# A change to a kernel

A Trainium2 kernel in raw Bass. Each change is traced through the code before it is run; then its result is given, and at the end why.

## The inputs

From the reference program:

~~~python
D_MODEL = 2048
BATCH = 1
SEQ = 256
DEPTH = 1
N_HEADS = 16
QK_NOPE_DIM = 128
ROPE_DIM = 64
V_HEAD_DIM = 128
Q_LORA_RANK = 512
KV_LORA_RANK = 512
MLA_WIDTH = N_HEADS * V_HEAD_DIM
CONV_WIDTH = D_MODEL
CONV_K = 3
ROPE_THETA = 10000.0
RMS_EPS = 1e-6
BLOCK_Q = 128
IN_SPLIT = [
    Q_LORA_RANK,
    KV_LORA_RANK,
    ROPE_DIM,
    MLA_WIDTH,
    CONV_WIDTH,
    CONV_WIDTH,
    CONV_WIDTH,
    CONV_WIDTH,
    D_MODEL,
    D_MODEL,
]
IN_TOTAL = sum(IN_SPLIT)
CHUNK = 64
N_META = 16
Q_BLOCK = 128
N_BRANCH = 2
BRANCH_WIDTH = D_MODEL // 2
HD_A = 128
H_A = BRANCH_WIDTH // HD_A
KV_A = H_A // 2
ROT_A = HD_A // 4
H_IDX = D_MODEL // 128
D_IDX = 64
ROT_IDX = D_IDX // 4
TOPK_MAX = 256
DK_B = 128
H_B = BRANCH_WIDTH // DK_B
DV_B = BRANCH_WIDTH // H_B
ROPE_THETA_2 = 500000.0
EPS = 1e-6
N_IN = sum(SPLIT_SIZES)
_drawn_inputs = setup_inputs
def setup_inputs(seed=0):
    out = dict(first_inputs(seed))
    for name, value in second_inputs(seed + 1).items():
        if name != "x":
            out[name + "_2"] = value
    return out
def setup_inputs(seed=0):
    import zlib
    import numpy as np
    out = dict(_drawn_inputs(seed))
    spreads = {}
    factors = {'q_a_norm_g': 8.0,
     'kv_a_norm_g': 8.0,
     'post_norm_g': 3.682,
     'hgrn_lb_logits_2': 8.0,
     'norm_g_2': 5.945,
     'q_norm_g_2': 8.0,
     'k_norm_g_2': 8.0,
     'idx_k_norm_g_2': 8.0,
     'hgrn_out_norm_g_2': 8.0}
    for name, (base, spread) in spreads.items():
        noise = np.random.default_rng([zlib.crc32(name.encode()), seed]).standard_normal(out[name].shape)
        drawn = base * np.exp(spread * noise) if base else spread * noise
        out[name] = __import__('jax').numpy.asarray(drawn.astype(out[name].dtype))
    for name, factor in factors.items():
        out[name] = (out[name] * factor).astype(out[name].dtype)
    return out
~~~

## The kernel

This version passes the check below. Parts that the changes do not touch are left out, as marked.

~~~python
from collections import deque
from contextlib import ExitStack
import numpy as np
import concourse.bass as bass
from concourse import mybir
F32 = mybir.dt.float32
F32R = mybir.dt.float32r
I32 = mybir.dt.int32
U8 = mybir.dt.uint8
ALU = mybir.AluOpType
ACT = mybir.ActivationFunctionType
AX = mybir.AxisListType.X
P = 128
D = 2048
KT = D // P
S = 256
NMETA = 16
T = S + NMETA
EPS = 1e-6
NEG = -1e30
H1, DN, RD, DV, LORA = 16, 128, 64, 128, 512
# ... lines 22 to 26 left out
HA, KVA, HI, DI, HB = 8, 4, 16, 64, 8
# ... lines 28 to 34 left out
N_RAW, N_SPLIT, LEAD = 4, 3, 2
CONSTS = {}
# ... lines 37 to 98 left out
    def wait_ge(self, sem, value):
        if sem is not None and self.seen.get(sem.name, 0) < value:
            self.eng.wait_ge(sem, value)
            self.seen[sem.name] = value
# ... lines 103 to 108 left out
        self.kind, self.args, self.of, self.raised = kind, args, of, {}
# ... lines 110 to 115 left out
        self.sem, self.count, self.steps, self.done, self.split, self.used = sem, {}, [], {}, {}, {}
    def add(self, kind, *args, marks="", dma="", **of):
        s = Step(kind, args, of)
        for names, by in ((marks, 1), (dma, 16)):
            for name in names.split():
                self.count[name] = self.count.get(name, 0) + by
                s.raised.setdefault(name, []).append((self.sem(name), self.count[name]))
        self.steps.append(s)
        return s
# ... lines 125 to 127 left out
        self.ring, self.slot, self.after = ring, slot, after
    def ends(self, mark):
        self.ring.ended[self.slot] = mark
# ... lines 131 to 133 left out
    def take(self):
        j = self.turn % len(self.ended)
        self.turn += 1
        after, self.ended[j] = self.ended[j], None
        assert after is not None
        return Use(self, j, after)
# ... lines 140 to 149 left out
COLS = lambda m: slice(m * P, (m + 1) * P)
# ... lines 151 to 197 left out
        p.end = len(units)
    return units
def plan_work(sem):
    plan = Plan(sem)
    add, done = plan.add, plan.done
    ph = phases()
    units = plan.units = units_of(ph)
    banks, side, scratch, heads = Ring(5), Ring(3), Ring(5), Ring(3)
    stats, prob, prob_t, prob_m = Ring(6), Ring(2), Ring(2), Ring(2)
    issued = {"load": 0, "split": 0}
    pending, active, deferred = deque(), [], deque()
    width = [3]
# ... lines 210 to 225 left out
    def pump():
        for job in list(active):
            if next(job, "end") == "end":
                active.remove(job)
        if pending and len(active) < width[0]:
            job = pending.popleft()
# ... lines 232 to 234 left out
    def later(step, tiles=4):
        deferred.append([tiles, step])
# ... lines 237 to 243 left out
    def run(p, evac):
        out, two = {}, len(p.groups[0][2]) > 4
        for i in range(p.first, p.end):
            split_to(i + LEAD)
            u = units[i]
            for m, tile in enumerate(u.tiles):
# ... lines 250 to 261 left out
                    out[m].ends(evac(u.g, m, out[m].slot, s["proj"]))
                elif u.last and m % 2:
                    evac(u.g, m - 1, out[m].slot, s["proj"])
                    out[m].ends(evac(u.g, m, out[m].slot, s["proj"]))
            if not (p.hold and i == p.end - 1):
# ... lines 267 to 286 stand in the diff
    def rope(kind, k, ready, tables, rows=P):
        dup = kind in ("kr", "ki")
        b, s, b2 = side.take(), scratch.take(), None
        st = add("rope", kind, k, marks="rope_rot rope_sin rope_out" + (" rope_dup rope_cos" if dup else ""),
                 bank=b, scratch=s, ready=ready, tables=tables, dup=Use(side, 0, NEVER))
        b.ends(st["rope_sin"])
        s.ends(st["rope_out"])
        if dup:
            b2 = st.of["dup"] = side.take()
            b2.ends(st["rope_cos"])
        done[kind, k] = st["rope_out"]
    def rope_later(kind, k, ready, tables, rest=0):
        yield
        rope(kind, k, ready, tables)
        for _ in range(rest):
# ... lines 302 to 307 left out
    for _ in range(N_RAW - 1):
# ... lines 309 to 318 left out
        b, sc = side.take(), scratch.take() if k else None
# ... lines 320 to 342 left out
        for _ in range(5):
# ... lines 344 to 353 left out
        for which in (1, 0):
# ... lines 355 to 411 left out
    def attention1(h):
        b, p, st = side.take(), prob.take(), stats.take()
# ... lines 414 to 447 left out
    def bgate(j):
# ... lines 449 to 453 left out
    def zconv(j):
# ... lines 455 to 475 left out
    pending.extend(attention1(h) for h in range(H1))
# ... lines 477 to 498 left out
    def silu_times(name, ring, y, free, wait=0):
        def evac(g, m, pb, got):
# ... lines 501 to 510 left out
            if wait:
                later(gate_y, wait)
            else:
                gate_y()
            later(split_y, 7)
            return s["evac"]
        return evac
    run(ph["zmla"], silu_times("zm", heads, "attn", "oc_used"))
    run(ph["gmla"], sigmoid_to("gm", [("attn", H1 - 1)]))
    done["h_used"] = plan.used[ph["gmla"].end - 1]
    def merge(name, gate, other, free):
        def evac(g, m, pb, got):
            k = 4 * g + m
            sc = scratch.take()
            s = add("merge", name, k, marks="evac merged", pb=pb, got=got, scratch=sc, gate=done[gate, k], other=done[other, k])
            sc.ends(s["merged"])
            done[name + "_z"] = s["evac"]
            def split_y():
                done[name, k] = add("merge_split", name, k, marks="op_hi op_lo", y=s["merged"], free=done[free])["op_lo"]
            later(split_y, 7)
            return s["evac"]
# ... lines 532 to 546 stand in the diff
        yield
        sc, sc2 = scratch.take(), scratch.take()
        s = add("meta_scale", marks="meta_prod meta_sq", scratch=sc, scratch2=sc2)
        yield
        s = add("meta_split", marks="op_hi op_lo meta_acc", scratch=sc, scratch2=sc2, prod=s["meta_prod"], sq=s["meta_sq"])
        sc.ends(s["op_lo"])
        sc2.ends(s["meta_acc"])
        done["meta"], done["meta_acc"] = s["op_lo"], s["meta_acc"]
        yield
        yield from factor("rm", [done["meta_acc"]])
    pending.append(meta_operand())
    done["x_again"] = add("load_x_again", dma="ld_xagain")["ld_xagain"]
# ... lines 559 to 606 stand in the diff
        yield
        b, hd = side.take(), heads.take()
        s = add("ki_turn", marks="ki_t wi head_sq", bank=b, head=hd, x=t)
        b.ends(s["wi"])
        done["wi"] = s["wi"]
        yield
        b, r = yield from row_factor("ki", [s["head_sq"]], wait=2, head=hd)
        s = add("ki_norm", marks="normed ki_gain", bank=b, row=r, turned=s["ki_t"])
# ... lines 615 to 619 left out
        pending.extend(index_head(h) for h in range(HI))
    def evac_ki(g, m, pb, got):
        s = add("ki", marks="evac", pb=pb, got=got)
        pending.append(ki_job(s["evac"]))
# ... lines 624 to 629 left out
    def ka_job(k, t):
# ... lines 631 to 633 left out
        b, r = yield from row_factor("ka", [s["head_sq"]], wait=2, head=hd)
# ... lines 635 to 644 left out
    def qa_job(h, t):
        if "q_gain" not in done:
            done["q_gain"] = add("q_gain", marks="q_gain")["q_gain"]
        hd, st = heads.take(), stats.take()
# ... lines 649 to 692 left out
        pending.extend(attention2(h) for h in range(HA))
    attended = [0]
    def attention2(h):
        b, p, st = side.take(), prob.take(), stats.take()
# ... lines 697 to 716 left out
        sc = scratch.take()
# ... lines 718 to 725 left out
        sc = scratch.take()
# ... lines 727 to 730 left out
    def recurrence(pr):
# ... lines 732 to 759 left out
        for j in range(2):
            pending.append(out_norm(2 * pr + j, s["rec_out"]))
    def out_norm(h, o):
        hd = heads.take()
        s = add("o_sq", h, marks="head_sq", head=hd, o=o)
        yield
        b, r = yield from row_factor("on", [s["head_sq"]], head=hd)
        s = add("o_norm", h, marks="o_norm", bank=b, row=r)
        b.ends(s["o_norm"])
        hd.ends(s["o_norm"])
        done["o", h] = s["o_norm"]
    def level_masks():
        for _ in range(10):
            yield
        first_over = [done["x1_kept"], done["x1_acc"], done["h2", KT - 1], done["mg", KT - 1]]
        done["meta_clear"] = add("clear_meta", marks="meta_clear", free=first_over)["meta_clear"]
        clear_halves("ki", first_over)
        done["lvl"] = add("levels", marks="lvl")["lvl"]
    pending.append(level_masks())
    run(ph["qi"], evac_qi)
    run(ph["ki"], evac_ki)
    run(ph["ka"], evac_ka)
    run(ph["va"], token_major("va"))
    run(ph["qa2"], evac_qa2)
    width[0] = 2
# ... lines 785 to 787 left out
    def recurrences():
        while attended[0] < HA:
# ... lines 790 to 806 left out
    run(ph["za"], silu_times("ya", gate_ring, "attn2", "mg_used", wait=2))
# ... lines 808 to 820 left out
        for _ in range(4):
# ... lines 822 to 840 left out
KEYS = (NMETA + P, T)
PART = ((0, KEYS[0]), (KEYS[0], KEYS[0] + KEYS[1]))
# ... lines 843 to 850 left out
class Memory:
# ... lines 852 to 859 left out
        self.arena = sb("arena", [P, 72 * 256])
# ... lines 861 to 863 left out
        self.fac = sb("factor", [P, 3, T])
        self.small = sb("small", [P, 256])
        self.scratch = [sb(f"scratch{i}", [P, T])[:, :] for i in range(5)]
        self.heads = [sb(f"head_factor{i}", [P, T])[:, :] for i in range(3)]
        self.acc_a, self.acc_b = sb("acc_a", [P, S])[:, :], sb("acc_b", [P, S])[:, :]
        psum = [ctx.enter_context(nc.psum_tensor(f"bank{i}", [P, 512], F32))[:, :] for i in range(8)]
        self.proj, self.side = psum[:5], psum[5:]
# ... lines 871 to 881 left out
        self.OUT1, self.GM, self.XR = r(40, 16, KT, S), self.K1, r(24, 16, KT, S)
# ... lines 883 to 890 left out
        self.acc_m, self.rkv_col, self.q_gain = s2[:, 40:56], s2[:, 56:58], s2[:, 58:59]
        self.wiT = small3[:, :]
        self.R, self.RR, self.RQ = self.fac[:, 0, 0:S], self.fac[:, 1, 0:S], self.fac[:, 2, 0:S]
# ... lines 894 to 907 left out
        self.x1_dram = nc.dram_tensor("x1_kept", [P, KT * S], F32, kind="Internal").ap()
# ... lines 909 to 921 left out
    def c(self, name):
        lo, hi = CONSTS[name]
# ... lines 924 to 943 left out
    def rope_of(self, kind, k):
# ... lines 945 to 949 left out
        if kind == "ki":
            return self.KI, c("rot_i"), c("cos_i"), c("sin_i"), c("dup64"), DI
        if kind == "qi":
            return self.QI[:, k, :], c("rot_i1"), c("cos_i")[:, NMETA:T], c("sin_i")[:, NMETA:T], None, P
        if kind == "ka":
            return self.KA[:, k, :], c("rot_a"), c("cos_a"), c("sin_a"), None, P
        return self.QA[:, k, :], c("rot_a"), c("cos_a")[:, NMETA:T], c("sin_a")[:, NMETA:T], None, P
    def halves_of(self, kind):
# ... lines 958 to 979 stand in the diff
    starts = [0] if width < P else list(range(0, width - P + 1, P))
    if width > P and width % P:
        starts.append(width - P)
    return starts, min(width, P)
def sync_engine(nc, m, a, plan, S_):
    sp, dma = Stream(nc.sync, None), nc.sync.dma_start
    rows = lambda ap: ap.rearrange("(k p) -> k p", p=P)
    def load_pre(s):
        sp.wait_ge(*s.of["zero"])
        dma(m.rows_in[ROWS["pre"]:ROWS["pre"] + 16, :], rows(a["pre_norm_g"])).then_inc(S_("ld_pre"), 16)
    def load(s):
# ... lines 991 to 994 left out
        dst = m.raw[:, i % N_RAW, 0:u.size].rearrange("p (k n) -> p k n", k=u.nk)
        dma(dst, src).then_inc(S_(f"raw{i % N_RAW}"), 16)
    def load_con(s):
        dma(m.con[:, P:], a["const_f"][:, P:L0]).then_inc(S_("ld_con"), 16)
    def load_rows(s):
# ... lines 1000 to 1008 left out
        dma(m.x_meta[0:NMETA, :], a["meta_tokens_2"]).then_inc(S_("ld_meta"), 16)
# ... lines 1010 to 1013 left out
    def x1_keep(s):
        sp.wait_ge(*plan.done["x1", KT - 1])
        dma(m.x1_dram, m.XR.rearrange("p k n -> p (k n)")).then_inc(S_("ld_x1kept"), 16)
    def load_late(s):
        sp.wait_ge(*plan.done["mg", KT - 1])
        dma(m.late, a["const_f"][:, L0:CONSTS["late"][1]]).then_inc(S_("ld_late"), 16)
        dma(m.lvl_in, a["const_lvl"]).then_inc(S_("ld_lvl"), 16)
    def load_x1_back(s):
        sp.wait_ge(*plan.done["x1_kept"])
# ... lines 1023 to 1029 left out
    def end(s):
# ... lines 1031 to 1036 left out
def tensor_engine(nc, m, plan, S_):
    pe, done = Stream(nc.tensor, None), plan.done
    turn = nc.tensor.transpose
    ident, ones = m.c("ident"), m.c("ones")
    heads_kv = lambda w: w.rearrange("p (h x) -> p h x", h=2)[:, :, P:2 * P]
    def mm(dst, lhsT, rhs, start=True, stop=True):
        return nc.tensor.matmul(dst, lhsT, rhs, start=start, stop=stop, skip_group_check=True)
    def operand_ready(name, k):
        if name in ("h2", "h2_all"):
            pe.wait_ge(*done["meta"])
            pe.wait_ge(*done["h2", k])
        elif name in ("lat_q", "lat_kv", "oc", "zm", "mg", "ya", "yb", "mg2", "h"):
            pe.wait_ge(*done[name, k])
    def tile(s):
        i, t = s.args
        u, slot = plan.units[i], i % N_SPLIT
# ... lines 1053 to 1058 left out
        dst = m.out_of(u, t, s.of["bank"].slot)
        kind, j = u.tiles[t][0], int(u.tiles[t][1])
        for k in range(u.nk):
# ... lines 1062 to 1065 left out
            if kind == "f":
                inst = mm(dst, hi_w[:, k, COLS(j)], x_hi, first, False)
                inst = mm(dst, hi_w[:, k, COLS(j)], x_lo, False, False)
                inst = mm(dst, lo_w[:, k, COLS(j)], x_hi, False, last)
            else:
# ... lines 1071 to 1073 left out
                inst = mm(to, x_hi[:, COLS(j)], w_hi, first, False)
                inst = mm(to, x_lo[:, COLS(j)], w_hi, False, False)
                inst = mm(to, x_hi[:, COLS(j)], w_lo, False, last)
        if u.last:
            inst.then_inc(S_("proj"), 1)
        elif t == len(u.tiles) - 1:
            inst.then_inc(S_("used"), 1)
# ... lines 1081 to 1083 left out
        bank = s.of["bank"]
# ... lines 1085 to 1088 left out
    def x_tile(s):
        k, = s.args
        bank = s.of["bank"]
        pe.wait_ge(S_("ld_ident"), 16)
        pe.wait_ge(S_(f"ld_x{k // 4}"), 16)
        pe.wait_ge(*bank.after)
        b = m.side[bank.slot]
        turn(b[:, 0:P], m.x_in[:, 0, COLS(k)], ident)
# ... lines 1097 to 1116 stand in the diff
        pe.wait_ge(*s.of["powers"])
        kept = m.stats[s.of["st"].slot][0:w, 0:len(starts)] if keep is None else keep
        at = 0
        for j, lo in enumerate(starts):
            new = lo + w - at
            inst = mm(b[:, at:at + new], kept[:, j:j + 1].to_broadcast([w, P]), ident[0:w, w - new:w])
            at += new
        inst.then_inc(S_("rf_row"), 1)
    def cols(s):
        bank = s.of["bank"]
        pe.wait_ge(*done["rows"])
        pe.wait_ge(*bank.after)
        turn(m.side[bank.slot][:, 0:P], m.rows_in, ident).then_inc(S_("cols_t"), 1)
    def angle(s):
        bank = s.of["bank"]
        pe.wait_ge(*done["pos_f"])
        pe.wait_ge(*bank.after)
        mm(m.side[bank.slot][:, 0:S], ones[0:1, :], m.pos_f).then_inc(S_("ang_t"), 1)
    def meta_turn(s):
        bank = s.of["bank"]
# ... lines 1137 to 1139 left out
        for k in range(KT):
            inst = turn(b[:, k * NMETA:(k + 1) * NMETA], m.x_meta[0:NMETA, COLS(k)], ident[0:NMETA, 0:NMETA])
        inst.then_inc(S_("meta_t"), 1)
    def rope(s):
        x, rot, cos, sin, dup, rows = m.rope_of(*s.args)
# ... lines 1145 to 1150 left out
        mm(m.side[b.slot][:, 0:w], rot[0:rows, :], x[0:rows, :]).then_inc(S_("rope_rot"), 1)
        if dup is not None:
            b = s.of["dup"]
            pe.wait_ge(*b.after)
            mm(m.side[b.slot][:, 0:w], dup[0:rows, :], x[0:rows, :]).then_inc(S_("rope_dup"), 1)
    def scores1(s):
# ... lines 1157 to 1167 left out
        mm(b[:, P:3 * P], qr[:, P:S], kr, False, True).then_inc(S_("at_score"), 1)
# ... lines 1169 to 1183 left out
    def ki_turn(s):
# ... lines 1185 to 1202 left out
    def index(s):
# ... lines 1204 to 1208 left out
        for blk, (lo, hi) in enumerate(PART):
            inst = mm(b[:, lo:hi], m.QI[:, h // 2, COLS(blk)], m.KI2[:, h % 2, 0:KEYS[blk]])
        inst.then_inc(S_("at_score"), 1)
    def scores2(s):
# ... lines 1213 to 1217 left out
        for blk, (lo, hi) in enumerate(PART):
            inst = mm(b[:, lo:hi], m.QA[:, h, COLS(blk)], m.KA[:, g, 0:KEYS[blk]])
        inst.then_inc(S_("at_score"), 1)
    def turn2(s):
# ... lines 1222 to 1226 left out
        for j, lo in enumerate((lo0, lo1, lo1 + P)):
            turn(b[:, COLS(j)], p[:, lo:lo + P], ident)
        for blk in range(2):
            inst = turn(b2[0:NMETA, COLS(blk)], p[:, PART[blk][0]:PART[blk][0] + NMETA], ident)
# ... lines 1231 to 1241 left out
    def rec_diag(s):
# ... lines 1243 to 1248 left out
        for j in range(4):
            inst = mm(b[:, COLS(j)], m.kK[:, COLS(j)], q[:, COLS(j)])
        inst.then_inc(S_("rec_t"), 1)
    def rec_level(s):
# ... lines 1253 to 1259 left out
        for j in range(4):
            inst = mm(b[:, j * half:(j + 1) * half], m.kL[:, COLS(j)], right(m.qL[:, COLS(j)]))
# ... lines 1262 to 1268 left out
    def rec_state(s):
# ... lines 1270 to 1275 left out
        for j in range(2):
            w = COLS(2 * pr + j)
            mm(b[:, COLS(j)], m.kM[:, w], m.IB[:, 0, w])
            inst = mm(b[:, S + j * P:S + (j + 1) * P], m.kd[:, COLS(j)], m.IB[:, 1, w])
        inst.then_inc(S_("state_t"), 1)
    def rec_out(s):
# ... lines 1282 to 1287 left out
        for j in range(2):
            w = COLS(2 * pr + j)
            for blk in range(2):
                x = slice(j * S + blk * P, j * S + (blk + 1) * P)
                mm(b[:, x], m.IB[:, 1 + blk, w], m.A[:, x], True, False)
                inst = mm(b[:, x], m.St[:, blk * S + j * P:blk * S + (j + 1) * P], m.qL[:, x], False, True)
        inst.then_inc(S_("rec_o"), 1)
    def meta_keys(s):
# ... lines 1296 to 1299 left out
        for j in range(4):
            h = 4 * half + j
            inst = turn(b[0:NMETA, COLS(j)], m.kL[:, h * NMETA:(h + 1) * NMETA], ident)
# ... lines 1303 to 1310 left out
    does = dict(tile=tile, constants=constants, pre_cols=pre_cols, x_tile=x_tile, row_sum=row_sum, row_spread=row_spread,
                cols=cols, angle=angle, meta_turn=meta_turn, rope=rope, scores1=scores1, turn1=turn1, mix1=mix1,
                ki_turn=ki_turn, qa_sum=qa_sum, tok_turn=tok_turn, index=index, scores2=scores2, turn2=turn2,
# ... lines 1314 to 1318 left out
def scalar_engine(nc, m, a, plan, S_):
    sc, done, act = Stream(nc.scalar, S_("act_own")), plan.done, nc.scalar.activation
# ... lines 1321 to 1327 left out
        u, r, slot = plan.units[i], i % N_RAW, i % N_SPLIT
        sc.wait_ge(*plan.split[i, "raw"])
        sc.wait_ge(*s.of["free"])
        for src, dst in parts_of(u, m.raw[:, r, 0:u.size], m.whi[:, slot, 0:u.size]):
# ... lines 1332 to 1334 left out
    def x_tile(s):
# ... lines 1336 to 1339 left out
        dst = m.acc_b
        if k:
            sc.wait_ge(*s.of["scratch"].after)
            dst = m.scratch[s.of["scratch"].slot][:, 0:S]
# ... lines 1344 to 1348 left out
        which, = s.args
# ... lines 1350 to 1358 left out
    def latent(s):
        which, t = s.args
        x = m.LAT[:, 4 * (which == "kv") + t, :]
        sc.wait_ge(*s["evac"])
        dst = m.acc_a if which == "q" else m.acc_b
        if t:
            sc.wait_ge(*s.of["scratch"].after)
            dst = m.scratch[s.of["scratch"].slot][:, 0:S]
        act(dst, x, ACT.Square).then_inc(S_("sq"), 1)
    def latent_split(s):
        which, t = s.args
# ... lines 1370 to 1380 left out
    def exponentials(s, parts):
        p, st = m.prob[s.of["prob"].slot], m.stats[s.of["st"].slot]
        for i, (lo, hi) in enumerate(parts):
# ... lines 1384 to 1404 left out
    def zconv(s):
        sc.wait_ge(*s["evac"])
        sc.wait_ge(*s.of["head"].after)
        act(m.heads[s.of["head"].slot][:, 0:S], m.scratch[s.of["scratch"].slot][:, 0:S], ACT.Sigmoid).then_inc(S_("sig"), 1)
    def conv_split(s):
# ... lines 1410 to 1413 left out
        act(m.ob_hi[:, k, 0:S], m.u_t[:, t, :], ACT.Copy).then_inc(S_("op_hi"), 1)
    def gate(s):
        name, k = s.args
        dst = {"gc": m.G1, "gm": m.GM, "ga": m.GA, "gb": m.GB}[name]
# ... lines 1418 to 1420 left out
        act(dst[:, k, :], m.scratch[s.of["scratch"].slot][:, 0:S], ACT.Sigmoid).then_inc(S_("gate"), 1)
    def z_sig(s):
        name, k = s.args
        ring = m.heads if name == "zm" else m.prob + m.prob_t
        sc.wait_ge(*s["evac"])
        sc.wait_ge(*s.of["head"].after)
        act(ring[s.of["head"].slot][:, 0:S], m.scratch[s.of["scratch"].slot][:, 0:S], ACT.Sigmoid).then_inc(S_("sig"), 1)
    def z_split(s):
# ... lines 1429 to 1432 left out
        act(m.operand(name, k)[0], y[:, k, :], ACT.Copy).then_inc(S_("op_hi"), 1)
    def merge_split(s):
        name, k = s.args
        y = m.G1 if name == "mg" else m.GA
        sc.wait_ge(*s.of["y"])
        sc.wait_ge(*s.of["free"])
        act(m.operand(name, k)[0], y[:, k, :], ACT.Copy).then_inc(S_("op_hi"), 1)
    def out1(s):
        k, = s.args
        ps, use = m.proj[s.of["pb"]][:, 0:S], s.of["scratch"]
# ... lines 1443 to 1449 stand in the diff
    def meta_scale(s):
        use = s.of["scratch2"]
        sc.wait_ge(*done["meta_T"])
        sc.wait_ge(*use.after)
        act(m.scratch[use.slot][:, 0:S], m.metaT, ACT.Square).then_inc(S_("meta_sq"), 1)
    def meta_split(s):
        prod = m.scratch[s.of["scratch"].slot][:, 0:S].rearrange("p (k n) -> p k n", k=KT)
        sc.wait_ge(*s.of["prod"])
        sc.wait_ge(*done["zm_used"])
# ... lines 1459 to 1467 stand in the diff
        use = s.of["head"]
        sc.wait_ge(*use.after)
        sc.wait_ge(*s.of["x"])
        act(m.heads[use.slot][0:DI, :], m.KI[0:DI, :], ACT.Square).then_inc(S_("head_sq"), 1)
    def ki_norm(s):
        sc.wait_ge(*s["normed"])
        act(m.KI[0:DI, :], m.KI[0:DI, :], ACT.Copy, scale=m.col("ikn")[0:DI, :]).then_inc(S_("ki_gain"), 1)
    def ka_sq(s):
        k, = s.args
        use = s.of["head"]
        sc.wait_ge(*use.after)
        sc.wait_ge(*s.of["x"])
        act(m.heads[use.slot], m.KA[:, k, :], ACT.Square).then_inc(S_("head_sq"), 1)
    def qa_sq(s):
        h, = s.args
        use = s.of["head"]
        sc.wait_ge(*use.after)
        sc.wait_ge(*s.of["x"])
        act(m.heads[use.slot][:, 0:S], m.QA[:, h, :], ACT.Square).then_inc(S_("head_sq"), 1)
# ... lines 1487 to 1489 left out
    def tok_turn(s):
        name, k = s.args
        dst, b = m.VA if name == "va" else m.IB, m.side[s.of["bank"].slot]
# ... lines 1493 to 1495 left out
        act(dst[0:NMETA, 0, COLS(k)], b[0:NMETA, S:S + P], ACT.Copy).then_inc(S_("tok"), 1)
    def index(s):
        use = s.of["prob"]
        sc.wait_ge(*s["at_score"])
        sc.wait_ge(*use.after)
        act(m.prob[use.slot], m.side[s.of["bank"].slot][:, 0:416], ACT.Relu).then_inc(S_("relu"), 1)
    def scores2(s):
        exponentials(s, PART)
    def turn2(s):
# ... lines 1505 to 1510 left out
        act(m.prob_m[pm.slot][0:NMETA, :], m.side[s.of["bank2"].slot][0:NMETA, 0:S], ACT.Copy).then_inc(S_("at_ptm"), 1)
# ... lines 1512 to 1519 left out
    def qb(s):
        k, = s.args
        use = s.of["scratch"]
        sc.wait_ge(*s["evac"])
        sc.wait_ge(*use.after)
        act(m.scratch[use.slot][:, 0:S], m.QB[:, k, :], ACT.Sigmoid).then_inc(S_("sig"), 1)
    def meta_keys(s):
        half, = s.args
        sc.wait_ge(*s["km_t"])
        act(m.kM[0:NMETA, half * 512:(half + 1) * 512], m.side[s.of["bank"].slot][0:NMETA, :], ACT.Copy).then_inc(S_("km"), 1)
# ... lines 1530 to 1541 left out
    def o_sq(s):
        h, = s.args
        use = s.of["head"]
        sc.wait_ge(*use.after)
        sc.wait_ge(*s.of["o"])
        act(m.heads[use.slot][:, 0:S], m.QB[:, h, :], ACT.Square).then_inc(S_("head_sq"), 1)
# ... lines 1548 to 1550 left out
        sc.wait_ge(*done["rec_over"])
        sc.wait_ge(*done["ya", 7])
        act(m.OT[:, :, COLS(k)], m.side[s.of["bank"].slot][:, 0:S].rearrange("p (b n) -> p b n", b=2),
            ACT.Copy).then_inc(S_("x1_turned"), 1)
    does = dict(first_loads=first_loads, split=split, constants=constants, x_tile=x_tile, x_keep=x_keep, sine=sine,
# ... lines 1556 to 1562 stand in the diff
        if s.kind in does:
            does[s.kind](s)
def parts_of(u, src, dst):
    if not u.phase.pairs:
        return [(src, dst)]
    view, out = src.rearrange("p (k h x) -> p k h x", h=2, x=HD), dst.rearrange("p (k y) -> p k y", y=2 * HD)
    return [(view[:, :, :, lo:hi], out[:, :, at:at + 2 * (hi - lo)].rearrange("p k (h x) -> p k h x", h=2))
            for lo, hi, at in ((0, DN, 0), (DN, HD, 2 * DN))]
def vector_engine(nc, m, plan, S_):
    ve, done = Stream(nc.vector, S_("dve_own")), plan.done
    v = nc.vector
    tt, ts, stt = v.tensor_tensor, v.tensor_scalar, v.scalar_tensor_tensor
    def split(s):
        i, = s.args
        u, r, slot = plan.units[i], i % N_RAW, i % N_SPLIT
        raw = m.raw[:, r, 0:u.size]
        hi, lo = (parts_of(u, raw, w[:, slot, 0:u.size]) for w in (m.whi, m.wlo))
        for j, ((src, high), (_, low)) in enumerate(zip(hi, lo)):
# ... lines 1581 to 1588 left out
        v.tensor_copy(m.cols[:, 0:16], m.side[s.of["bank"].slot][:, 0:16]).then_inc(S_("pre_cols"), 1)
# ... lines 1590 to 1592 left out
        v.tensor_copy(m.xT[:, k, :], m.side[s.of["bank"].slot][:, 0:S]).then_inc(S_("x_T"), 1)
    def x_lo(s):
        k, = s.args
        ve.wait_ge(*s.of["hi"])
        stt(m.hb_lo[:, k, :], m.xT[:, k, :], m.col("pre", k), m.hb_hi[:, k, :].bitcast(F32),
# ... lines 1598 to 1604 stand in the diff
        ve.wait_ge(*s["rf_sum"])
        ve.wait_ge(*st.after)
        ts(f, m.side[s.of["bank"].slot][0:w, 0:len(starts)], 1.0 / n, EPS, ALU.mult, ALU.add).then_inc(S_("rf_mean"), 1)
    def factor_out(s):
        what, = s.args
        dst = m.factor_of(what)
        ve.wait_ge(*s.of["row"])
        v.tensor_copy(dst, m.side[s.of["bank"].slot][:, 0:dst.shape[1]]).then_inc(S_("rf_out"), 1)
    def cols(s):
        ve.wait_ge(*s["cols_t"])
        v.tensor_copy(m.cols[:, 16:P], m.side[s.of["bank"].slot][:, 16:P]).then_inc(S_("cols"), 1)
# ... lines 1616 to 1623 left out
        which, = s.args
# ... lines 1625 to 1630 left out
    def angle_rest(s):
        which, = s.args
        ang, k_ = m.scratch[s.of["ang"].slot][:, 0:S], m.scratch[s.of["turns"].slot][:, 0:S]
        dst = m.rope1[:, which, :]
# ... lines 1635 to 1640 left out
    def sine(s):
        which, = s.args
        dst = m.rope1[:, which, :]
# ... lines 1644 to 1647 left out
        ts(dst, dst, 3.14159250, -3.14159250, ALU.min, ALU.max).then_inc(S_("sine_arg"), 1)
# ... lines 1649 to 1665 left out
        for mark in marks:
# ... lines 1667 to 1672 left out
        which, t = s.args
        out_by(s, m.LAT[:, 4 * (which == "kv") + t, :], m.R, done["r1"])
    def latent_split(s):
        which, t = s.args
# ... lines 1677 to 1691 left out
    def rope(s):
        x, rot, cos, sin, dup, rows = m.rope_of(*s.args)
        w, use = x.shape[1], s.of["scratch"]
# ... lines 1695 to 1709 left out
        for mark in s.of["free"]:
# ... lines 1711 to 1713 left out
    def softmax(s, parts):
        p, st = m.prob[s.of["prob"].slot], s.of["st"]
# ... lines 1716 to 1718 left out
        for i, (lo, hi) in enumerate(parts):
# ... lines 1720 to 1723 left out
        for i, (lo, hi) in enumerate(parts):
# ... lines 1725 to 1746 left out
    def bgate(s):
        j, t = s.args
        out_by(s, m.u_t[:, t, :], m.u_t[:, t, :], s.of["taps"])
    def zconv(s):
        out_by(s, scratch_of(s), m.R)
    def conv_split(s):
        j, t = s.args
        k = 4 * j + t
        ve.wait_ge(*s["op_hi"])
        tt(m.ob_lo[:, k, 0:S], m.u_t[:, t, :], m.ob_hi[:, k, 0:S].bitcast(F32), ALU.subtract).then_inc(S_("op_lo"), 1)
# ... lines 1757 to 1771 left out
    def z_split(s):
        name, k = s.args
        y = {"zm": m.Q1, "ya": m.QA, "yb": m.QB}[name]
        hi, lo = m.operand(name, k)
        ve.wait_ge(*s["op_hi"])
        tt(lo, y[:, k, :], hi.bitcast(F32), ALU.subtract).then_inc(S_("op_lo"), 1)
    def merge(s):
        name, k = s.args
        out_by(s, scratch_of(s), (m.GM if name == "mg" else m.GB)[:, k, :], s.of["gate"])
    def merge_split(s):
        name, k = s.args
        y = m.G1 if name == "mg" else m.GA
        hi, lo = m.operand(name, k)
        ve.wait_ge(*s["op_hi"])
        tt(lo, y[:, k, :], hi.bitcast(F32), ALU.subtract).then_inc(S_("op_lo"), 1)
    def meta_scale(s):
        use = s.of["scratch"]
        gains = m.cols[:, ROWS["norm2"]:ROWS["norm2"] + KT].unsqueeze(2).to_broadcast([P, KT, NMETA])
        prod = m.scratch[use.slot][:, 0:S].rearrange("p (k n) -> p k n", k=KT)
        ve.wait_ge(*done["meta_T"])
        ve.wait_ge(*use.after)
        tt(prod, m.metaf, gains, ALU.mult).then_inc(S_("meta_prod"), 1)
    def meta_split(s):
        prod = m.scratch[s.of["scratch"].slot][:, 0:S].rearrange("p (k n) -> p k n", k=KT)
        sq = m.scratch[s.of["scratch2"].slot][:, 0:S].rearrange("p (k n) -> p n k", k=KT)
        ve.wait_ge(*s["op_hi"])
        tt(m.ob_lo[:, :, 0:NMETA], prod, m.ob_hi[:, :, 0:NMETA].bitcast(F32), ALU.subtract).then_inc(S_("op_lo"), 1)
        ve.wait_ge(*s.of["sq"])
# ... lines 1800 to 1809 stand in the diff
        ve.wait_ge(*done["x_again"])
        tt(m.XR[:, k, :], m.OUT1[:, k, :], m.XR[:, k, :], ALU.add).then_inc(S_("x1"), 1)
    def x1_finish(s):
        k, = s.args
        ve.wait_ge(*done["h2_hi", k])
        stt(m.ob_lo[:, k, NMETA:T], m.XR[:, k, :], m.col("norm2", k), m.ob_hi[:, k, NMETA:T].bitcast(F32),
            ALU.mult, ALU.subtract).then_inc(S_("op_lo"), 1)
    def layer2_free():
        ve.wait_ge(*done["x1_acc"])
        ve.wait_ge(*done["x1_kept"])
        ve.wait_ge(*done["h2", KT - 1])
    def ki(s):
        layer2_free()
        out_by(s, m.KI, m.F2, done["f2"], done["rm"])
    def qi(s):
# ... lines 1825 to 1827 left out
        ve.wait_ge(*done["f2"])
# ... lines 1829 to 1855 left out
    def ki_turn(s):
        b = m.side[s.of["bank"].slot][:, 0:S].rearrange("p (b n) -> p b n", b=2)
        ve.wait_ge(*s["ki_t"])
        ts(m.wiT.rearrange("p (b h) -> p b h", b=2), b[:, :, DI:DI + HI], W_SCALE, None, ALU.mult).then_inc(S_("wi"), 1)
    def ki_norm(s):
        ve.wait_ge(*s.of["row"])
        ve.wait_ge(*s.of["turned"])
        tt(m.KI[0:DI, :], m.KI[0:DI, :], m.side[s.of["bank"].slot][0:DI, 0:T], ALU.mult).then_inc(S_("normed"), 1)
# ... lines 1864 to 1870 left out
    def qa_sum(s):
        st = s.of["st"]
# ... lines 1873 to 1881 left out
        for blk, (lo, hi) in enumerate(PART):
# ... lines 1883 to 1889 left out
        for blk, (lo, hi) in enumerate(PART):
            ve.step(v.memset(m.score2[0:CHUNK, hi - CHUNK:hi], MASKED))
    def select_best(s):
        for blk, (lo, hi) in enumerate(PART):
# ... lines 1894 to 1901 left out
    def scores2(s):
# ... lines 1903 to 1908 left out
        for blk, (lo, hi) in enumerate(PART):
            inst = stt(m.prob[p.slot][:, lo:hi], b[:, lo:hi], m.q_factor[:, 2 * h + blk:2 * h + blk + 1],
# ... lines 1911 to 1980 left out
    def rec_state(s):
        b = m.side[s.of["bank"].slot]
        ve.wait_ge(*s["state_0"])
        for j in range(2):
            inst = stt(m.St[:, S + j * P:S + (j + 1) * P], m.St[:, COLS(j)], m.Cb[:, j * S + P - 1:j * S + P],
                       b[:, S + j * P:S + (j + 1) * P], ALU.mult, ALU.add)
        inst.then_inc(S_("state_1"), 1)
# ... lines 1988 to 1997 left out
    does = dict(clear_halves=clear_halves, split=split, constants=constants, zero_rows=zero_rows, pre_cols=pre_cols, x_tile=x_tile, x_lo=x_lo,
                row_sum=row_sum, factor_out=factor_out, cols=cols, angle=angle, turns=turns, angle_rest=angle_rest,
# ... lines 2000 to 2003 left out
                x1_scale=x1_scale, x1_add=x1_add, x1_finish=x1_finish, ki=ki, qi=qi, ka=ka, qa2=qa2, tok=tok, fb=fb,
# ... lines 2005 to 2012 left out
def pool_engine(nc, m, plan, S_):
    po, done = Stream(nc.gpsimd, S_("pool_own")), plan.done
    tt = nc.gpsimd.tensor_tensor
    def constants(s):
        po.wait_ge(*done["con"])
    def add_square(s, acc):
        po.wait_ge(*s["sq"])
        po.wait_ge(*before(s["sq_acc"]))
        tt(acc, acc, m.scratch[s.of["scratch"].slot][:, 0:S], ALU.add).then_inc(S_("sq_acc"), 1)
    def x_tile(s):
        if s.args[0]:
            add_square(s, m.acc_b)
    def latent(s):
# ... lines 2026 to 2036 stand in the diff
        tt(f if keep is None else keep, f, m.c("neg_half")[0:w, :].to_broadcast([w, len(starts)]), ALU.pow).then_inc(S_("rf_pow"), 1)
    def qa_sum(s):
        h, = s.args
        po.wait_ge(*s["rf_mean"])
        tt(m.q_factor[:, 2 * h:2 * h + 2], m.stats[s.of["st"].slot][:, 0:2], m.c("neg_half").to_broadcast([P, 2]),
           ALU.pow).then_inc(S_("rf_pow"), 1)
    def rope(s):
        x, rot, cos, sin, dup, rows = m.rope_of(*s.args)
        if dup is None:
            po.wait_ge(*s.of["ready"])
            po.wait_ge(*s["rope_rot"])
            po.wait_ge(*done[s.of["tables"]])
            t = po.step(tt(x, x, cos, ALU.mult))
            po.wait_ge(*t)
            po.wait_ge(*s["rope_sin"])
            tt(x, x, m.scratch[s.of["scratch"].slot][:, 0:x.shape[1]], ALU.add).then_inc(S_("rope_out"), 1)
    def clear_meta(s):
        for mark in s.of["free"]:
            po.wait_ge(*mark)
# ... lines 2056 to 2058 left out
    def rr(s):
        po.wait_ge(*done["r1"])
        po.wait_ge(*done["k", H1 - 1])
        tt(m.RR, m.R, m.R, ALU.mult).then_inc(S_("rr"), 1)
    def bgate(s):
        j, t = s.args
        po.wait_ge(*s["evac"])
        tt(m.u_t[:, t, :], m.u_t[:, t, :], m.R, ALU.mult).then_inc(S_("conv_b"), 1)
    def zconv(s):
        j, t = s.args
        z, y = m.scratch[s.of["scratch"].slot][:, 0:S], m.u_t[:, t, :]
        po.wait_ge(*s["sig"])
        tt(z, z, m.heads[s.of["head"].slot][:, 0:S], ALU.mult).then_inc(S_("silu"), 1)
        po.wait_ge(*s["silu"])
        po.wait_ge(*s.of["y"])
        tt(y, z, y, ALU.mult).then_inc(S_("gated"), 1)
    def z_gate(s):
        name, k = s.args
        ring = m.heads if name == "zm" else m.prob + m.prob_t
        y = {"zm": m.Q1, "ya": m.QA, "yb": m.QB}[name][:, k, :]
        z = m.scratch[s.of["scratch"].slot][:, 0:S]
        po.wait_ge(*s.of["sig"])
        tt(z, z, ring[s.of["head"].slot][:, 0:S], ALU.mult).then_inc(S_("silu"), 1)
        po.wait_ge(*s["silu"])
        po.wait_ge(*s.of["y"])
        tt(y, z, y, ALU.mult).then_inc(S_("gated"), 1)
    def merge(s):
        name, k = s.args
        y = (m.G1 if name == "mg" else m.GA)[:, k, :]
# ... lines 2088 to 2104 stand in the diff
            else:
                tt(m.acc_b, m.acc_b, sq, ALU.add).then_inc(S_("sq_acc"), 1)
    def qb(s):
        k, = s.args
        po.wait_ge(*s["sig"])
        tt(m.QB[:, k, :], m.QB[:, k, :], m.scratch[s.of["scratch"].slot][:, 0:S], ALU.mult).then_inc(S_("qb"), 1)
    def levels(s):
        po.wait_ge(*done["lvl_in"])
        po.wait_ge(*done["meta"])
        nc.gpsimd.tensor_copy(m.lvl, m.lvl_in).then_inc(S_("lvl"), 1)
    def rec_scale(s):
        pr, li = s.args
        h = LEVELS[li]
        left = lambda x: x.rearrange("p (b x) -> p b x", x=2 * h)[:, :, 0:h]
        po.wait_ge(S_("rec_k"), pr + 1)
        po.wait_ge(*s.of["before"])
# ... lines 2121 to 2127 stand in the diff
            does[s.kind](s)
def build(nc, a, out):
    with ExitStack() as ctx:
        handles = {}
        def sem(name):
# ... lines 2133 to 2160 left out
~~~

## The check

Each version is built for the chip and then run in the instruction-level simulator with its race detector on. The run must end, and the outputs must be finite and agree with the reference within bounds. A version can fail by a data race, a semaphore race, a deadlock, NaN or inf, wrong values, a read of memory that it has not written, or a refusal by the build. The simulator fills memory that was never written with NaN and refuses most reads of bytes that still belong to an earlier tile.

## Change 1, to the kernel above

~~~diff
--- before.py
+++ after.py
@@ -267,20 +267,28 @@
                 split_to(i + N_SPLIT)
             if (i - p.first) % p.period == p.period - 1:
                 pump()
-    def row_factor(what, squares, wait=1, head=None):
+    def row_factor(what, squares, wait=1, head=None, extra=()):
         st, b = stats.take(), side.take()
-        s = add("row_sum", what, marks="rf_sum rf_mean rf_pow", bank=b, st=st, squares=squares, head=head)
+        s = add("row_sum", what, marks="rf_sum rf_mean rf_pow", bank=b, st=st, squares=squares, head=head, extra=extra)
         b.ends(s["rf_mean"])
+        for use, mark in extra:
+            use.ends(s["rf_sum"])
         for _ in range(wait):
             yield
         b = side.take()
         r = add("row_spread", what, marks="rf_row", bank=b, powers=s["rf_pow"], st=st, head=head)
         st.ends(r["rf_row"])
         return b, r["rf_row"]
-    def factor(what, squares, delay=0, head=None):
+    def yield_of(job):
+        while True:
+            try:
+                next(job)
+            except StopIteration as end:
+                return end.value
+    def factor(what, squares, delay=0, head=None, extra=()):
         for _ in range(delay):
             yield
-        b, t = yield from row_factor(what, squares, head=head)
+        b, t = yield from row_factor(what, squares, head=head, extra=extra)
         s = add("factor_out", what, marks="rf_out", bank=b, row=t)
         b.ends(s["rf_out"])
         done[what] = s["rf_out"]
@@ -532,15 +540,16 @@
         return evac
     run(ph["omla"], merge("mg", "gm", "yc", "h_used"))
     done["zm_used"] = plan.used[ph["omla"].end - 1]
-    last_head = heads.take()
+    out_extra = []
     def evac_w(g, m, pb, got):
         k = 4 * g + m
-        sc = scratch.take() if 0 < k < KT - 1 else last_head if k else None
-        s = add("out1", k, marks="sq evac_act" + (" sq_acc" if 0 < k < KT - 1 else ""), pb=pb, got=got, scratch=sc)
-        if 0 < k < KT - 1:
+        sc = scratch.take() if k else None
+        s = add("out1", k, marks="sq evac_act" + (" sq_acc" if 0 < k < KT - 3 else ""), pb=pb, got=got, scratch=sc)
+        if 0 < k < KT - 3:
             sc.ends(s["sq_acc"])
             done["out_sq"] = s["sq_acc"]
-        done["out_sq_last"] = s["sq"]
+        elif k:
+            out_extra.append((sc, s["sq"]))
         done["out", k] = s["evac_act"]
         return s["evac_act"]
     def meta_operand():
@@ -559,48 +568,41 @@
     run(ph["wout"], evac_w)
     drain()
     done["mg_used"] = plan.used[ph["wout"].end - 1]
-    for _ in factor("rp", [done["out_sq"], done["out_sq_last"]], head=last_head):
-        pass
-    last_head.ends(done["rp"])
+    post = row_factor("rp", [done["out_sq"]], extra=out_extra)
+    post_bank, done["rp"] = yield_of(post)
     def x1_scale(k):
-        done["scaled", k] = add("x1_scale", k, marks="scaled")["scaled"] if k < 2 else \
-            add("x1_scale", k, marks="scaled_pool")["scaled_pool"]
+        done["scaled", k] = add("x1_scale", k, marks="scaled", bank=post_bank)["scaled"]
+        if k == KT - 1:
+            post_bank.ends(done["scaled", k])
     def x1_finish(k):
-        sc, sq = done["x1_sq", k]
-        s = add("x1_finish", k, marks="op_lo" + (" sq_acc" if k < KT - 1 else ""), scratch=sc, sq=sq)
+        done["h2", k] = add("x1_finish", k, marks="op_lo")["op_lo"]
+    def x1_square(k):
+        sc = scratch.take()
+        s = add("x1_square", k, marks="sq" + (" sq_acc" if k < KT - 1 else ""), scratch=sc)
         if k < KT - 1:
             sc.ends(s["sq_acc"])
             done["x1_acc"] = s["sq_acc"]
-        done["h2", k] = s["op_lo"]
+        else:
+            pending.appendleft(factor("f2", [done["x1_acc"]], extra=[(sc, s["sq"])]))
     def x1_tile(k):
         if k == 0:
             x1_scale(0)
-        if k + 2 < KT:
-            x1_scale(k + 2)
         s = add("x1_add", k, marks="x1", scaled=done["scaled", k])
-        if k == 0:
-            x1_scale(1)
+        if k + 1 < KT:
+            x1_scale(k + 1)
         done["x1", k] = s["x1"]
-        sc = scratch.take()
-        s = add("x1_hi", k, marks="op_hi sq", x1=s["x1"], scratch=sc)
-        done["h2_hi", k] = s["op_hi"]
-        done["x1_sq", k] = sc, s["sq"]
+        done["h2_hi", k] = add("x1_hi", k, marks="op_hi", x1=s["x1"])["op_hi"]
         if k:
             x1_finish(k - 1)
         if k == KT - 1:
             x1_finish(k)
             done["x1_kept"] = add("x1_keep", dma="ld_x1kept")["ld_x1kept"]
-            pending.appendleft(factor2())
-    def factor2():
-        yield
-        sc, sq = done["x1_sq", KT - 1]
-        yield from factor("f2", [done["x1_acc"], sq], head=sc)
-        sc.ends(done["f2"])
     for k in range(KT):
-        if k < 6:
+        if k < 4:
             x1_tile(k)
         else:
-            later(lambda k=k: x1_tile(k), 6 * (k - 5))
+            later(lambda k=k: x1_tile(k), 6 * (k - 3))
+        later(lambda k=k: x1_square(k), 7 * k + 5)
     s = add("load_late", dma="ld_late ld_lvl")
     done["late"], done["lvl_in"] = s["ld_late"], s["ld_lvl"]
     def ki_job(t):
@@ -958,22 +960,22 @@
         return self.KR2 if kind == "kr" else self.KI2
     def row_of(self, what, head):
         if what == "r1":
-            return self.acc_b, D, S, P, None, None
+            return self.acc_b, D, S, P, None
         if what == "rq":
-            return self.acc_a, LORA, S, P, None, None
+            return self.acc_a, LORA, S, P, None
         if what == "rkv":
-            return self.acc_b, LORA, S, P, None, self.rkv_col
+            return self.acc_b, LORA, S, P, self.rkv_col
         if what == "rm":
-            return self.acc_m, D, NMETA, P, None, None
+            return self.acc_m, D, NMETA, P, None
         if what == "rp":
-            return self.acc_a, D, S, P, self.heads[head.slot], None
+            return self.acc_a, D, S, P, None
         if what == "f2":
-            return self.acc_b, D, S, P, self.scratch[head.slot], None
+            return self.acc_b, D, S, P, None
         if what == "ki":
-            return self.heads[head.slot], DI, T, DI, None, None
+            return self.heads[head.slot], DI, T, DI, None
         if what == "ka":
-            return self.heads[head.slot], P, T, P, None, None
-        return self.heads[head.slot], P, S, P, None, None
+            return self.heads[head.slot], P, T, P, None
+        return self.heads[head.slot], P, S, P, None
     def factor_of(self, what):
         return {"r1": self.R, "rq": self.RQ, "rkv": self.RR, "rm": self.F2[:, 0:NMETA], "rp": self.RQ, "f2": self.F2M}[what]
 def starts_of(width):
@@ -1097,20 +1099,22 @@
         turn(b[:, P:S], m.x_in[:, 1, COLS(k)], ident).then_inc(S_("xt_t"), 1)
     def row_sum(s):
         what, = s.args
-        squares, n, width, rows, more, keep = m.row_of(what, s.of["head"])
+        squares, n, width, rows, keep = m.row_of(what, s.of["head"])
         starts, w = starts_of(width)
         b = m.side[s.of["bank"].slot]
         pe.wait_ge(*s.of["bank"].after)
         for mark in s.of["squares"]:
             pe.wait_ge(*mark)
         for j, lo in enumerate(starts):
-            inst = mm(b[0:w, j:j + 1], squares[0:rows, lo:lo + w], ones[0:rows, 0:1], True, more is None)
-            if more is not None:
-                inst = mm(b[0:w, j:j + 1], more[0:rows, lo:lo + w], ones[0:rows, 0:1], False, True)
+            inst = mm(b[0:w, j:j + 1], squares[0:rows, lo:lo + w], ones[0:rows, 0:1], j == 0, not s.of["extra"])
+        for use, mark in s.of["extra"]:
+            pe.wait_ge(*mark)
+            for j, lo in enumerate(starts):
+                inst = mm(b[0:w, j:j + 1], m.scratch[use.slot][0:rows, lo:lo + w], ones[0:rows, 0:1], False, True)
         inst.then_inc(S_("rf_sum"), 1)
     def row_spread(s):
         what, = s.args
-        squares, n, width, rows, more, keep = m.row_of(what, s.of["head"])
+        squares, n, width, rows, keep = m.row_of(what, s.of["head"])
         starts, w = starts_of(width)
         b = m.side[s.of["bank"].slot]
         pe.wait_ge(*s.of["bank"].after)
@@ -1443,7 +1447,7 @@
         sc.wait_ge(*s.of["got"])
         if use is not None:
             sc.wait_ge(*use.after)
-        dst = m.acc_a if k == 0 else m.heads[use.slot][:, 0:S] if k == KT - 1 else m.scratch[use.slot][:, 0:S]
+        dst = m.acc_a if k == 0 else m.scratch[use.slot][:, 0:S]
         act(dst, ps, ACT.Square).then_inc(S_("sq"), 1)
         sc.wait_ge(*done["attn", H1 - 1])
         act(m.OUT1[:, k, :], ps, ACT.Copy, scale=m.col("post", k)).then_inc(S_("evac_act"), 1)
@@ -1459,9 +1463,12 @@
         act(m.ob_hi[:, :, 0:NMETA], prod, ACT.Copy).then_inc(S_("op_hi"), 1)
     def x1_hi(s):
         k, = s.args
-        use = s.of["scratch"]
         sc.wait_ge(*s.of["x1"])
         act(m.ob_hi[:, k, NMETA:T], m.XR[:, k, :], ACT.Copy, scale=m.col("norm2", k)).then_inc(S_("op_hi"), 1)
+    def x1_square(s):
+        k, = s.args
+        use = s.of["scratch"]
+        sc.wait_ge(*done["x1", k])
         sc.wait_ge(*use.after)
         act(m.scratch[use.slot][:, 0:S], m.XR[:, k, :], ACT.Square).then_inc(S_("sq"), 1)
     def ki_turn(s):
@@ -1556,7 +1563,7 @@
                 bounds_exp=bounds_exp, meta_turn=meta_turn, latent=latent, latent_split=latent_split, v=v,
                 scores1=scores1, turn1=turn1, mix1=mix1, cgate=cgate, zconv=zconv, conv_split=conv_split, gate=gate,
                 z_sig=z_sig, z_split=z_split, merge_split=merge_split, out1=out1, meta_scale=meta_scale,
-                meta_split=meta_split, x1_hi=x1_hi, ki_turn=ki_turn, ki_norm=ki_norm, ka_sq=ka_sq, qa_sq=qa_sq,
+                meta_split=meta_split, x1_hi=x1_hi, x1_square=x1_square, ki_turn=ki_turn, ki_norm=ki_norm, ka_sq=ka_sq, qa_sq=qa_sq,
                 tok_turn=tok_turn, index=index, scores2=scores2, turn2=turn2, mix2=mix2, fb=fb, qb=qb,
                 meta_keys=meta_keys, rec_turn=rec_turn, rec_state=rec_state, rec_out=rec_out, o_sq=o_sq, x1_turn=x1_turn)
     for s in plan.steps:
@@ -1598,7 +1605,7 @@
             ALU.mult, ALU.subtract).then_inc(S_("op_lo"), 1)
     def row_sum(s):
         what, = s.args
-        squares, n, width, rows, more, keep = m.row_of(what, s.of["head"])
+        squares, n, width, rows, keep = m.row_of(what, s.of["head"])
         starts, w = starts_of(width)
         st = s.of["st"]
         f = m.stats[st.slot][0:w, 0:len(starts)]
@@ -1800,10 +1807,9 @@
         v.tensor_reduce(m.acc_m, sq, AX, ALU.add).then_inc(S_("meta_acc"), 1)
     def x1_scale(s):
         k, = s.args
-        if k < 2:
-            ve.wait_ge(*done["rp"])
-            ve.wait_ge(*done["out", k])
-            tt(m.OUT1[:, k, :], m.OUT1[:, k, :], m.RQ, ALU.mult).then_inc(S_("scaled"), 1)
+        ve.wait_ge(*done["rp"])
+        ve.wait_ge(*done["out", k])
+        tt(m.OUT1[:, k, :], m.OUT1[:, k, :], m.side[s.of["bank"].slot][:, 0:S], ALU.mult).then_inc(S_("scaled"), 1)
     def x1_add(s):
         k, = s.args
         ve.wait_ge(*s.of["scaled"])
@@ -2026,11 +2032,11 @@
         if s.args[1]:
             add_square(s, m.acc_a if s.args[0] == "q" else m.acc_b)
     def out1(s):
-        if 0 < s.args[0] < KT - 1:
+        if 0 < s.args[0] < KT - 3:
             add_square(s, m.acc_a)
     def row_sum(s):
         what, = s.args
-        squares, n, width, rows, more, keep = m.row_of(what, s.of["head"])
+        squares, n, width, rows, keep = m.row_of(what, s.of["head"])
         starts, w = starts_of(width)
         f = m.stats[s.of["st"].slot][0:w, 0:len(starts)]
         po.wait_ge(*s["rf_mean"])
@@ -2088,17 +2094,11 @@
         po.wait_ge(*s["evac"])
         po.wait_ge(*s.of["other"])
         tt(y, m.scratch[s.of["scratch"].slot][:, 0:S], y, ALU.add).then_inc(S_("merged"), 1)
-    def x1_scale(s):
-        k, = s.args
-        if k >= 2:
-            po.wait_ge(*done["rp"])
-            po.wait_ge(*done["out", k])
-            tt(m.OUT1[:, k, :], m.OUT1[:, k, :], m.RQ, ALU.mult).then_inc(S_("scaled_pool"), 1)
-    def x1_finish(s):
+    def x1_square(s):
         k, = s.args
         sq = m.scratch[s.of["scratch"].slot][:, 0:S]
         if k < KT - 1:
-            po.wait_ge(*s.of["sq"])
+            po.wait_ge(*s["sq"])
             po.wait_ge(*before(s["sq_acc"]))
             if k == 0:
                 nc.gpsimd.tensor_copy(m.acc_b, sq).then_inc(S_("sq_acc"), 1)
@@ -2121,7 +2121,7 @@
         po.wait_ge(*before(s["rec_C"]))
         tt(left(m.kL), left(m.kK), left(m.Rb), ALU.mult).then_inc(S_("rec_left"), 1)
     does = dict(clear_meta=clear_meta, constants=constants, x_tile=x_tile, latent=latent, out1=out1, row_sum=row_sum, qa_sum=qa_sum, rope=rope,
-                rr=rr, bgate=bgate, zconv=zconv, z_gate=z_gate, merge=merge, x1_scale=x1_scale, x1_finish=x1_finish,
+                rr=rr, bgate=bgate, zconv=zconv, z_gate=z_gate, merge=merge, x1_square=x1_square,
                 qb=qb, levels=levels, rec_scale=rec_scale)
     for s in plan.steps:
         if s.kind in does:
~~~

### Trace

1. The hunks in order.
 - `row_factor`, `factor`: new `extra`, a list of (scratch use, mark). `yield_of` runs a generator to its end and returns its value.
 - `evac_w`: scratch for k = 1..15. `sq_acc` only for k = 1..12; k = 13, 14, 15 go to `out_extra`. `last_head` is gone.
 - x1 block: "rp" stops at the spread and keeps a side PSUM bank as `post_bank`. `x1_scale` is all on the Vector engine. The squares become a separate `x1_square`, deferred by 7k+5 tiles. `x1_tile` is inline for k < 4, else deferred by 6(k-3).
 - `row_of`: five values instead of six.
 - PE `row_sum`: start is `j == 0`, with an extra accumulation loop.
 - Scalar: `out1` destination, `x1_hi` split, new `x1_square`.
 - Vector: `x1_scale` reads the side bank.
 - Pool: `out1` bound, `x1_scale` removed, `x1_finish` becomes `x1_square`.

2. Tuple shapes. Every return of `row_of` now has five items, and the four unpackings (PE `row_sum` and `row_spread`, Vector `row_sum`, Pool `row_sum`) take `squares, n, width, rows, keep`. "rkv" keeps `self.rkv_col` in last place. Closed.

3. Does `start` only at j = 0 spoil the sums? For width 256 the starts are [0, 128] and w = 128. Column 0 with start clears the written bits of the whole bank over four quadrants and overwrites. Column 1 without start finds its bit clear and overwrites. The extras then add to set bits. The PSUM page of the Trainium skill gives exactly this rule and names first_mm on the first matmul only, with disjoint columns, as a working idiom. For width 272 the starts are [0, 128, 144], three disjoint columns. For "ki" w is 128 as well, and for "rm" it is one column on 16 partitions. With several extras the flags stay False, so 13, 14 and 15 all add. Giving `stop` True more than once has no effect on the data, since last_mm behaves as 0x0. Closed.

4. Is the "rp" sum complete? k = 0 writes `acc_a` by Square. Pool adds k = 1..12 after `po.wait_ge(*s["sq"])`; the wait for k = 1 also covers k = 0, earlier on the same Scalar queue. `done["out_sq"]` is the mark of k = 12. PE waits for it, then for each `sq` of 13, 14, 15 before reading their scratches. That is 13 + 3 = 16 squares. Closed.

5. Scratch ring, 5 slots. Three uses stay open across the last group of `wout`, until `use.ends(s["rf_sum"])`. Two further takes fit; a third would trip `assert after is not None`. `meta_operand` takes two and was queued before the phase began. Its two uses end in its second step. The `run` of `wout` and the drain give no other visible take of three. The generator ends the three uses before the first `x1_square` take. Closed on the printed lines.

6. `post_bank` lifetime. The side ring has 3 slots. "rp" takes one bank, ended at `rf_mean`, and the next as `post_bank`, ended when `x1_scale(15)` is planned. That happens inside `x1_tile(14)`, at tile 6·11 = 66. Are there three side takes before that? `drain()` precedes "rp"; afterwards only `level_masks` is pending, and its printed body takes no bank. The `qi` evacuations and their ropes come at the end of their group. With 1024 columns (16 heads of 64), a group is 8 tiles, two per bank. If a unit holds one k-tile, there are 128 tiles in the phase. Unit size is in left-out lines. The deferral constants suit 128: the last one, 110, fits below it.

7. The new Vector operand: `tt(m.OUT1[...], m.OUT1[...], m.side[...][:, 0:S], ALU.mult)` has one PSUM input, which VectorE may read, and an SBUF output. The bank was written by `row_spread`, and `done["rp"]` is now its `rf_row`, which the instruction waits on. No other engine uses that bank until the `scaled` mark of k = 15. Closed.

8. Scale and add order. `x1_tile(0)` plans scale 0, add 0, scale 1; tile 3 plans scale 4; tile 14 plans scale 15. Each add finds `done["scaled", k]` and waits on it. `scaled` has one raiser, so its counts match the queue order. `scaled_pool` vanishes from both the plan and Pool. Closed.

9. Does the later x1 schedule make a cycle with weight splitting? PE needs `done["h2", k]` at unit k, about tile 8k. The steps are planned at 6(k-3), and `x1_finish(k)` comes in the step of k + 1, for k = 15 in its own: k = 4 at 12 against 32, k = 15 at 72 against 120. So the Vector queue reaches `x1_finish` before any split that needs that unit's slot released. Were a unit two k-tiles, need would be 4k and k = 15 would miss; the size is left out, and the passing version's own k = 15 at 60 plus several pumps for "f2" would barely fit 64 tiles, which speaks for 128.

10. `x1_square`. Tile 7k+5 exceeds 6(k-3) for every k, so the x1 mark comes earlier. Scalar waits for `done["x1", k]` and the scratch; Pool waits `s["sq"]`, then `before(s["sq_acc"])`. k = 0 copies into `acc_b`, k = 1..14 add, and k = 15 stays in scratch as the extra. That scratch ends at `rf_sum`. Sixteen squares again. The `sq` and `sq_acc` semaphores each still have one raising engine. Closed.

11. "f2" reaches `pending` at tile 110, unit 13. The next two pumps run sum, then spread and copy, by about unit 14 or 15. Users such as `ki` wait for `done["f2"]` on the Vector queue, so `factor_out` must be planned before. It is tight for `qi` but fits one pump per unit; `p.period` is left out.

12. Could the later squares lose to a clear? `level_masks` takes `done["x1_acc"]` after ten yields, about tile 88, when only squares up to 11 are planned. So `clear_meta` and `clear_halves` no longer wait for squares 12..14 to read `XR`. Their targets and their overlap with `XR` blocks 24..39 are left out. The old version left `sq` of k = 15 unordered too, so at least that column is not under the clears. This stays open.

13. `layer2_free` looks up `done["x1_acc"]` after planning, so it gets square 14; `ki` also waits for "f2", which follows square 15 through PE. Closed.

14. Weighing. Arithmetic, flags, rings and marks close. The riskiest access is the late Scalar read of `XR` in `x1_square`. Ordinary overwriters are held by `layer2_free`, and "f2" covers the last square in `ki`; only the clears at step 12 are unproved, as a possible race. The tight "f2" timing is the other risk, as a deadlock. Neither is shown by printed lines, so a pass is forecast.

Verdict before the run: it passes the check (chance of passing: 70 in 100).

### Result

The version failed with a data race.

~~~text
RaceCondition: Single-core race (core 0)
WRITE(arena) without proper synchronization with prior op READ(arena) which is Activation instruction #729, but this WRITE is only synchronized with Activation instructions through #727.
Prior Instruction I-1888 : ACT Activation wait:S[sq_acc]>=41 out=[dt.float32@scratch2_set:[[272, 128], [1, 256]]] in=[dt.float32@arena_set+9216:[[18432, 128], [1, 256]], 0, 1, 0] func=ActivationFunctionType.Square  update:S[sq]++1
Current Instruction I-25306 :  PL Memset out=[dt.float32@arena_set+9216:[[18432, 128], [1, 1024]]] mode=Const constant=0 
~~~

## Trying a fix

Step 12 left this open. The READ is Square of `XR` block 12 (9216 = 36·256, `XR` starting at block 24); the WRITE is Pool's 1024-column Memset, likely `clear_meta`, over blocks 12..15. `first_over` must cover all sixteen squares; "f2" does, once `level_masks` waits until it is planned.

~~~diff
--- before.py
+++ after.py
@@ -774,5 +774,7 @@
         for _ in range(10):
             yield
-        first_over = [done["x1_kept"], done["x1_acc"], done["h2", KT - 1], done["mg", KT - 1]]
+        while "f2" not in done:
+            yield
+        first_over = [done["x1_kept"], done["f2"], done["h2", KT - 1], done["mg", KT - 1]]
         done["meta_clear"] = add("clear_meta", marks="meta_clear", free=first_over)["meta_clear"]
         clear_halves("ki", first_over)
~~~

The "f2" mark follows `rf_sum`, which waits for the sum of squares 0..14 and for square 15, so both clears come after every read of `XR`. The clears move to about the end of the `qi` phase, still ahead of the `ki` rope. The remaining risk is a deadlock: a left-out user of the clears placed earlier, or "f2" planned after a `qi` evacuation that waits for it, which the race may have hidden. A pass is likelier. Chance of passing: 75 in 100.

The patched version passed the check.

The pass confirms that both clears may wait for "f2", and that the deadlock feared in the forecast does not occur. It does not test the guessed tile counts, and the patched version was not run on a chip. The order is real, so this cures the fault. "`first_over` must cover all sixteen squares" is too wide for the Memset shown: it hits blocks 12..15. The clears, and `levels` with them, are now placed only after "f2" is planned; the Memset had to follow square 15, planned at tile 110, in any case. The body of `clear_meta` and the target of `clear_halves` are in left-out lines, so that the Memset is `clear_meta` is read from its engine and its blocks.

## Why change 1 failed

A mark covers only reads ordered before it, and `done["x1_acc"]` names whichever of squares 0..14 was planned last. The overview page of the Trainium skill gives the rule: engines run independently unless a semaphore orders them. Before the change, `x1_tile(15)` came at tile 60, so the name already held square 14's mark when `level_masks` read it. A chip could be harmed (not run): squares could read zeros and corrupt "f2".

The trace in hindsight. Step 12 reached the spot, "only squares up to 11 are planned", and left it open; step 14 then forecast a pass. The excuse in step 12, "at least that column is not under the clears", is false: the Memset covers k = 12..15.

Step 12 also assumed that the old kernel left square 15 unordered, though that kernel had passed the race detector. There the "f2" `row_sum` was likely planned before the clear, so Pool's `po.wait_ge(*s["rf_mean"])` stood ahead of it and followed square 15. In the failing version "f2" is queued only at tile 110; the patched version makes `level_masks` wait until it is planned.

The printed `first_over` held `x1_kept` and `h2` of the last tile, both marks of readers of `XR`. That list, under that name, pointed to clears that overwrite `XR`, so every new late reader of the cleared blocks had to be covered by a mark there or by an earlier wait on the clearing engine.

To carry over. When a change postpones reads of a buffer, find each overwriter and check that the waits ahead of it are ordered after every read of the bytes it overwrites. Where it is planned by its own tile or pump count, check which step's mark a name holds at that moment.
